# A change to a kernel

A Trainium2 kernel in raw Bass. Each change is traced through the code before it is run; then its result is given, and at the end why.

## The inputs

From the reference program:

~~~python
D_MODEL = 1024
BATCH = 1
SEQ = 2048
DEPTH = 2
N_META = 16
N_MIXERS = 2
N_CONV_LAYERS = (DEPTH + 1) // 2
N_GLA_LAYERS = DEPTH // 2
DN_ALPHA = (2 * DEPTH) ** 0.25
DN_BETA = (8 * DEPTH) ** -0.25
LN_EPS = 1e-5
RMS_EPS = 1e-6
CONV_CH = D_MODEL
CONV_TAPS = 31
CONV_IN = 3 * CONV_CH
GLA_HEADS = 4
GLA_DK = D_MODEL // 2
GLA_DV = D_MODEL
GLA_HK = GLA_DK // GLA_HEADS
GLA_HV = GLA_DV // GLA_HEADS
GLA_GATE_RANK = 16
GLA_TAU = 16.0
GLA_CHUNK = 64
GLA_IN = 2 * GLA_DK + 2 * GLA_DV + GLA_GATE_RANK
DEPTH_2 = 1
D_MIX = D_MODEL
D_ATTN = D_MIX // 2
D_POOL = D_MIX - D_ATTN
HEAD_DIM = 64
N_Q_HEADS = D_ATTN // HEAD_DIM
N_KV_HEADS = 2
Q_PER_KV = N_Q_HEADS // N_KV_HEADS
D_KV = N_KV_HEADS * HEAD_DIM
WINDOW = 128
BLOCK = 128
N_BUCKETS = 32
MAX_DISTANCE = 128
POOL_WINDOWS = (2, 4, 8, 16)
N_POOL_GROUPS = len(POOL_WINDOWS)
POOL_GROUP = D_POOL // N_POOL_GROUPS
D_IN = 2 * D_ATTN + 2 * D_KV + 2 * D_POOL
EPS = 1e-6
NEG = -1e30
_drawn_inputs = setup_inputs
def setup_inputs(seed=0):
    out = dict(first_inputs(seed))
    for name, value in second_inputs(seed + 1).items():
        if name != "x":
            out[name + "_2"] = value
    return out
def setup_inputs(seed=0):
    import zlib
    import numpy as np
    out = dict(_drawn_inputs(seed))
    spreads = {}
    factors = {'conv_b_in': 8.0,
     'conv_b_dw': 8.0,
     'conv_norm_g': 8.0,
     'conv_norm_b': 8.0,
     'conv_b_out': 2.975,
     'gla_b_a': 8.0,
     'gla_norm_g': 8.0,
     'attn_sink_2': 8.0}
    for name, (base, spread) in spreads.items():
        noise = np.random.default_rng([zlib.crc32(name.encode()), seed]).standard_normal(out[name].shape)
        drawn = base * np.exp(spread * noise) if base else spread * noise
        out[name] = __import__('jax').numpy.asarray(drawn.astype(out[name].dtype))
    for name, factor in factors.items():
        out[name] = (out[name] * factor).astype(out[name].dtype)
    return out
~~~

## The kernel

This version passes the check below. Parts that the changes do not touch are left out, as marked.

~~~python
from contextlib import ExitStack
import numpy as np
import concourse.bass as bass
from concourse import mybir
F32 = mybir.dt.float32
F16 = mybir.dt.float16
ACT = mybir.ActivationFunctionType
ALU = mybir.AluOpType
P = 128
D = 1024
KT = D // P
SEQ = 2048
META = 16
L = META + SEQ
DEPTH = 2
ALPHA = (2 * DEPTH) ** 0.25
LN_EPS = 1e-5
# ... lines 18 to 20 left out
WS = 256.0
# ... lines 22 to 26 left out
class Mem:
    def __init__(self, nc, ctx, stage):
        self.nc, self.ctx, self.stage = nc, ctx, stage
# ... lines 30 to 34 left out
    def sb(self, name, shape, dt=F32):
        return self.ctx.enter_context(self.nc.sbuf_tensor(f"{self.stage}_{name}", shape, dt))
    def ps(self, name, shape, dt=F32):
        return self.ctx.enter_context(self.nc.psum_tensor(f"{self.stage}_{name}", shape, dt))
    def sem(self, name):
        self.sems.append(self.nc.alloc_semaphore(name=f"{self.stage}_{name}"))
        return self.sems[-1]
class Ahead:
    def __init__(self, nc):
        self.nc, self.sem, self.count = nc, nc.alloc_semaphore(name="loaded_ahead"), 0
    def load(self, sp, dst, src):
        sp.dma_start(dst, src).then_inc(self.sem, 16)
        self.count += 16
def w_out_room(H):
    return H[:, :, :].rearrange("p k n -> p (k n)").bitcast(F32)[:, 0:KT * D].rearrange("p (k n) -> p k n", k=KT)
def w_out_rows(w_out):
    return w_out.rearrange("(k p) n -> p k n", p=P)
def three_pass(nc, out, w_hi, w_lo, x_hi, x_lo, first, last):
    nc.tensor.matmul(out, w_hi, x_hi, start=first, stop=False)
    nc.tensor.matmul(out, w_hi, x_lo, start=False, stop=False)
    return nc.tensor.matmul(out, w_lo, x_hi, start=False, stop=last)
def conv_mix(nc, ahead, next_w, xT, conv_w, conv_prm, gate_z, H_hi, H_lo, C):
    with ExitStack() as ctx:
        m = Mem(nc, ctx, "cm")
        NW = 3 * P
        xs = C[:, :].rearrange("p (k n) -> p k n", k=KT)
        ws = m.sb("w_stage", [P, KT * NW])
        w_hi = m.sb("w_hi", [P, 2, KT, NW], F16)
        w_lo = m.sb("w_lo", [P, 2, KT, NW], F16)
        prm = m.sb("prm", [P, KT * NPRM])
# ... lines 65 to 68 left out
        ident = m.sb("ident", [P, P])
        glu = m.sb("glu", [P, 2, HALO + L])
        sig = m.sb("sig", [P, 2, TW[0]])
        sz = m.sb("sz", [P, 2, TW[0]])
# ... lines 73 to 77 left out
        s_prm = m.sem("prm_loaded")
        s_wh = m.sem("w_hi_done")
        s_wl = m.sem("w_lo_done")
# ... lines 81 to 83 left out
        s_id, s_diag, s_pt, s_fin = m.sem("ident"), m.sem("diagonals"), m.sem("pe_taps_psum"), m.sem("pe_taps_added")
# ... lines 85 to 94 left out
        def loop(eng, step, last=None):
# ... lines 96 to 124 left out
                def split_w(j, b):
                    act.wait_ge(s_w, 16 * (j + 1))
                    nc.scalar.activation(w_hi[:, b].rearrange("p k n -> p (k n)"), ws[:, :], ACT.Copy,
                                         scale=WS).then_inc(s_wh, 1)
# ... lines 129 to 180 left out
            def _(pool):
                nc.gpsimd.memset(ident[:, :], 0.0).then_inc(s_id, 1)
                pool.wait_ge(s_id, 1)
                nc.gpsimd.affine_select(out=ident[:, :], in_=ident[:, :], compare_op=ALU.not_equal, fill=1.0, base=0,
                                        pattern=[[-1, P]], channel_multiplier=1).then_inc(s_id, 1)
# ... lines 186 to 214 left out
                def split_w(j, b):
                    dve.wait_ge(s_wh, j + 1)
                    nc.vector.scalar_tensor_tensor(out=w_lo[:, b].rearrange("p k n -> p (k n)"), in0=ws[:, :], scalar=WS,
                                                   in1=w_hi[:, b].rearrange("p k n -> p (k n)"), op0=ALU.mult,
                                                   op1=ALU.subtract).then_inc(s_wl, 1)
# ... lines 220 to 264 left out
        self.T, self.u = T, u
# ... lines 266 to 271 left out
        self.first = 0 if self.fixed and self.s == 0 else self.s * P + (META - P)
# ... lines 273 to 278 left out
NS = 1 + SEQ // P
LAST = NS - 1
GROUP = 4 * P
# ... lines 282 to 299 left out
def group_f32(M, k, T, start=None):
    c0, w = group_cols(T)
    start = c0 if start is None else start
    return span(M, start + k * L, w)
def group_split(M, k, T, first=0, n=None, start=None):
    c0, w = group_cols(T)
    start = c0 if start is None else start
    n = w if n is None else n
    M16 = M.bitcast(F16)
    return span(M16, (start + k * L) * 2 + first, n), span(M16, (start + k * L) * 2 + (w + first), n)
def row_cols(H, row, h, first=None):
    first = row.first if first is None else first
# ... lines 312 to 314 left out
def out_layer(nc, ahead, next_loads, stage, rows_in, vecs, rows_out, M, H_hi, H_lo, conv=None, pre_g=None,
              gain=None):
    g_dram, b_dram, bias_dram = vecs
    with ExitStack() as ctx:
        m = Mem(nc, ctx, stage)
        w_hi = m.sb("w_hi", [P, KT, D], F16)
        w_lo = m.sb("w_lo", [P, KT, D], F16)
        w_in = w_out_room(H_hi)
        loaded = ahead.count
        t = m.sb("rows", [P, 4, D])
        g_bc, b_bc = m.sb("g_bc", [P, D]), m.sb("b_bc", [P, D])
        bias_bc = m.sb("bias_bc", [P, D]) if bias_dram is not None else None
        pg_bc = m.sb("pre_g_bc", [P, D]) if pre_g is not None else None
        hn = m.sb("normed", [P, 2, D]) if pre_g is not None else None
        st = m.sb("bn_stats", [P, 2, 12])
        mv = m.sb("mean_var", [P, 2, 2])
        sd = m.sb("std", [P, 2, 3])
        s2 = m.sb("rms", [P, 2, 3])
        ident = m.sb("ident", [P, P])
        eps = m.sb("eps", [P, 3])
        po = [[m.ps(f"out{b}{h}", [P, 512]) for h in range(2)] for b in range(2)]
        pt = [m.ps(f"tr{h}", [P, 512]) for h in range(2)]
        LT = 2 if pre_g is None else 4
        ROUNDS = 2
        s_wh, s_wl = m.sem("w_hi_done"), m.sem("w_lo_done")
        s_vec, s_const, s_bias = m.sem("vectors_loaded"), m.sem("constants_set"), m.sem("bias_scaled")
        s_in = [m.sem(f"rows_loaded{q}") for q in range(4)]
        s_xb = m.sem("bias_added")
        s_mm = m.sem("out_psum")
        s_t = m.sem("residual_sum")
        s_bn = m.sem("bn_stats_done")
        s_mv = m.sem("mean_var_done")
        s_sd = m.sem("std_done")
        s_rs = m.sem("rstd_done")
        s_nm = m.sem("neg_mean_rstd_done")
        s_u = m.sem("normalized")
        s_g = m.sem("times_g")
        s_h = m.sem("h_done")
        s_st = [m.sem(f"h_stored{q}") for q in range(4)]
        s_tr, s_th, s_tl = m.sem("transposed"), m.sem("h_hi_done"), m.sem("h_lo_done")
# ... lines 355 to 366 left out
            prm = m.sb("norm_prm", [P, 2 * KT])
            ones = m.sb("ones_over_d", [P, P])
            rstd = m.sb("rstd", [P, GROUP])
            sl = m.sb("silu", [P, 2, GROUP])
            sz = m.sb("silu_z", [P, 2, GROUP])
            p_mu, p_e2 = m.ps("mean", [P, GROUP]), m.ps("mean_of_squares", [P, GROUP])
            c_sq, c_e2 = m.sem("c_squared"), m.sem("c_sums_added")
            c_msq, c_var, c_sd, c_rs = m.sem("c_mean_sq"), m.sem("c_var"), m.sem("c_std"), m.sem("c_rstd")
            c_d, c_n, c_sl, c_m = m.sem("c_centred"), m.sem("c_normed"), m.sem("c_silu"), m.sem("c_gated")
            c_hi, c_lo = m.sem("c_hi"), m.sem("c_lo")
# ... lines 377 to 394 left out
        with nc.Block() as block:
# ... lines 396 to 404 left out
                def load_gate(T, ks):
                    c0, w = group_cols(T)
                    for k in ks:
                        if not (is_meta(T) and k < 2):
                            sp.wait_ge(c_m, (T + 1) * KT + (k - 1))
                        z = gate_z[k]
                        sp.dma_start(sz[:, k % 2, 0:w], span(z, c0, w)).then_inc(c_sz[k % 2], 16)
# ... lines 412 to 483 left out
                def stats(T):
                    w = group_cols(T)[1]
                    act.wait_ge(c_e2, (T + 1) * KT + KT)
                    if not is_meta(T):
                        act.wait_ge(c_n, (T + 1) * KT)
                    nc.scalar.activation(rstd[:, 0:w], p_mu[:, 0:w], ACT.Square).then_inc(c_msq, 1)
                    act.wait_ge(c_var, T + 2)
                    nc.scalar.activation(rstd[:, 0:w], rstd[:, 0:w], ACT.Sqrt, bias=eps[:, 2:3]).then_inc(c_sd, 1)
# ... lines 492 to 548 left out
            def _(pe):
                def stats(T):
                    w = group_cols(T)[1]
                    for k in range(KT):
                        pe.wait_ge(s_const, NCONST)
                        if k == 0 and not is_meta(T):
                            pe.wait_ge(c_d, (T + 1) * KT)
                        nc.tensor.matmul(p_mu[:, 0:w], ones[:, :], group_f32(M, k, T), start=(k == 0), stop=(k == KT - 1))
                        pe.wait_ge(c_sq, (T + 1) * KT + (k + 1))
                        nc.tensor.matmul(p_e2[:, 0:w], ones[:, :], sl[:, k % 2, 0:w], start=(k == 0),
                                         stop=(k == KT - 1)).then_inc(c_e2, 1)
                def step(row):
                    if row.fixed and row.s == -1:
                        conv_part(stats, lambda T, ks: None, row)
                    if row.ok():
# ... lines 564 to 568 left out
                        for h in range(2):
                            for k in range(KT):
# ... lines 571 to 574 left out
                                mm = three_pass(nc, po[b][h][0:n, :], x_hi, x_lo, w_hi[:, k, cols], w_lo[:, k, cols],
# ... lines 576 to 579 left out
                    if old.ok():
                        n = old.n
                        src = t[0:n, old.r] if pre_g is None else hn[0:n, old.r % 2]
                        pe.wait_ge(s_h if pre_g is None else s_hn, old.s + 1)
                        for h in range(2):
# ... lines 585 to 587 left out
                            for q in range(4):
                                mm = nc.tensor.transpose(pt[h][:, q * P:q * P + n], src[:, (4 * h + q) * P:(4 * h + q + 1) * P],
# ... lines 590 to 593 left out
            def _(dve):
# ... lines 595 to 599 left out
                def stats(T):
                    w = group_cols(T)[1]
                    dve.wait_ge(c_e2, (T + 2) * KT)
                    dve.wait_ge(c_msq, T + 2)
                    nc.vector.tensor_tensor(rstd[:, 0:w], p_e2[:, 0:w], rstd[:, 0:w], ALU.subtract).then_inc(c_var, 1)
                    dve.wait_ge(c_sd, T + 2)
                    nc.vector.reciprocal(rstd[:, 0:w], rstd[:, 0:w]).then_inc(c_rs, 1)
                def tiles(T, ks):
# ... lines 608 to 622 left out
                    for k in ks:
                        n = (T + 1) * KT + k
                        hi, lo = group_split(M, k, T)
# ... lines 626 to 630 left out
                def step(row):
                    if row.ok():
# ... lines 633 to 638 left out
                        for h in range(2):
                            xh = x[:, h * 512:h * 512 + 512]
# ... lines 641 to 646 left out
                    if prev.ok():
                        h_ = t[0:prev.n, prev.r]
                        dve.wait_ge(s_vec, 16 * NVEC)
                        if row.ok():
                            dve.wait_ge(s_bn, 2 * row.s + 2)
                        dve.wait_ge(s_u, prev.s + 1)
                        nc.vector.tensor_tensor(h_, h_, g_bc[0:prev.n, :], ALU.mult).then_inc(s_g, 1)
                    if row.ok():
                        if not prev.ok():
                            dve.wait_ge(s_bn, 2)
                        nc.vector.bn_aggr(mv[0:n, b, :], st[0:n, b, :]).then_inc(s_mv, 1)
                        dve.wait_ge(s_sd, row.s + 1)
                        nc.vector.reciprocal(sd[0:n, b, 1:2], sd[0:n, b, 0:1]).then_inc(s_rs, 1)
                        dve.wait_ge(s_rs, row.s + 1)
                        nc.vector.scalar_tensor_tensor(out=sd[0:n, b, 2:3], in0=mv[0:n, b, 0:1], scalar=-1.0,
                                                       in1=sd[0:n, b, 1:2], op0=ALU.mult, op1=ALU.mult).then_inc(s_nm, 1)
                    if pre_g is not None:
                        o = row.plus(-3)
                        if o.ok():
                            q = o.r % 2
                            dve.wait_ge(s_sd2, o.s + 1)
                            nc.vector.reciprocal(s2[0:o.n, q, 2:3], s2[0:o.n, q, 1:2]).then_inc(s_rs2, 1)
                            dve.wait_ge(s_rs2, o.s + 1)
                            nc.vector.scalar_tensor_tensor(out=hn[0:o.n, q], in0=t[0:o.n, o.r], scalar=s2[0:o.n, q, 2:3],
                                                           in1=pg_bc[0:o.n, :], op0=ALU.mult, op1=ALU.mult).then_inc(s_hn, 1)
                    old = row.plus(-LT)
                    if old.ok():
                        for h in range(2):
                            dve.wait_ge(s_th, 2 * old.s + (h + 1))
                            nc.vector.tensor_tensor(row_cols(H_lo, old, h),
                                                    pt[h][:, :].rearrange("p (k n) -> p k n", k=4)[:, :, 0:old.n],
# ... lines 678 to 683 stand in the diff
TAU = 16.0
BLK = 32
NB = P // BLK
NG = 1 + SEQ // GROUP
NCH = 1 + SEQ // P
NPIECE = 512
QK_PIECES, VR_PIECES = KT * 2 * DK // NPIECE, KT * 2 * DV // NPIECE
PIECES = QK_PIECES + VR_PIECES
VSLOTS = 5
def spread(ap, n):
    return bass.AP(ap.tensor, ap.offset, [list(x) for x in ap.ap] + [[0, n]])
def spread_mid(ap, n):
    d = [list(x) for x in ap.ap]
    return bass.AP(ap.tensor, ap.offset, d[:-1] + [[0, n]] + d[-1:])
def chunks(G):
    return [(0, 0, META)] if G == 0 else [(4 * G - 3 + u, u * P, P) for u in range(4)]
def past(n):
    return None if isinstance(n, int) and n <= 0 else n
def gla_slot(M, i):
    first = (3 + i // 3) * L + i % 3 * NPIECE
    return M[:, first:first + NPIECE]
def gla_first_loads(M, w_heads, w_a):
    src = [w_a[:, h * NPIECE:(h + 1) * NPIECE] for h in range(2)]
    src += [w_heads[0, :, q * NPIECE:(q + 1) * NPIECE] for q in range(PIECES)]
    return [(gla_slot(M, i), x) for i, x in enumerate(src)]
def gla_mix(nc, ahead, next_w, w_heads, w_gate, M, H_hi, H_lo):
    with ExitStack() as ctx:
        m = Mem(nc, ctx, "gm")
        wqk = [m.sb("wqk_hi", [P, KT, 2 * DK], F16), m.sb("wqk_lo", [P, KT, 2 * DK], F16)]
        wvr = [m.sb("wvr_hi", [P, KT, 2 * DV], F16), m.sb("wvr_lo", [P, KT, 2 * DV], F16)]
# ... lines 714 to 732 left out
        og = m.sb("gated", [P, DV])
        ss = m.sb("o_stats", [P, 3])
        mask = m.sb("mask", [P, P])
        ident = m.sb("ident", [P, P])
        cst = m.sb("consts", [P, 3])
        zero, one, eps = cst[:, 0:1], cst[:, 1:2], cst[:, 2:3]
        loaded = ahead.count
# ... lines 740 to 745 left out
        s_wh, s_wl, s_wg = m.sem("w_hi_done"), m.sem("w_lo_done"), m.sem("gate_w_loaded")
# ... lines 747 to 751 left out
        s_lg, s_q, s_k = m.sem("logit_psum"), m.sem("q_psum"), m.sem("k_psum")
        s_x, s_ab, s_e, s_ln = m.sem("logit"), m.sem("abs"), m.sem("exp_abs"), m.sem("log1p")
        s_g, s_bm = m.sem("log_sigmoid"), m.sem("decay_rel")
        s_sc, s_sd = m.sem("scan"), m.sem("block_logs")
# ... lines 756 to 758 left out
        s_vr, s_v, s_re, s_rl, s_rg, s_rs = (m.sem("vr_psum"), m.sem("v_done"), m.sem("r_exp"), m.sem("r_log"),
# ... lines 760 to 782 left out
        def mixed(hd, c, n):
            T, u = (c - 1) // 4, (c - 1) % 4
            c0, w = group_cols(T) if c else (0, META)
# ... lines 786 to 801 left out
        def pairs(s):
            R = [(s - 1,) + c for c in chunks(s - 1)] if s >= 1 else []
            V = [(s,) + c for c in chunks(s)] if s < NG else []
# ... lines 805 to 814 left out
                def load(hd, qs):
                    for q in qs:
                        sp.wait_ge(s_wl, hd * PIECES + (2 if q < WIDE_PIECES + 2 else q + 1))
                        sp.dma_start(wst[:, q % 2, :], cols(hd, q, q + 1)).then_inc(s_w[q % 2], 16)
# ... lines 819 to 1213 left out
HD = 64
QT = D // 2 // P
BAND = 3 * P
NBLK = SEQ // P
HEADS = 2 * QT
PITCH = 4 * P
WCOLS = KT * 2 * P
def band(n):
    first, last = max(n - 1, 0), min(n + 1, NBLK - 1)
# ... lines 1223 to 1231 left out
    first = (QT + i) * L if i < 4 else (QT + i - 2) * L + WCOLS // 2
# ... lines 1233 to 1240 left out
        w = [m.sb("w_hi", [P, 2, KT, P], F16), m.sb("w_lo", [P, 2, KT, P], F16)]
        kT = m.sb("kT", [P, SEQ])
        v = m.sb("v", [P, NBLK, P])
        bias = m.sb("bias", [P, HEADS * BAND])
# ... lines 1245 to 1249 left out
        sg = m.sb("gate", [P, 2, GROUP])
        sb = m.sb("scores", [P, 2, 2, BAND])
# ... lines 1252 to 1254 left out
        og = m.sb("gated", [P, GROUP])
        mx, nm, sm, es, ri = (m.sb(x, [P, 2, 2]) for x in ("max", "neg_max", "sum", "sink_exp", "rsum"))
        ident = m.sb("ident", [P, P])
        one = m.sb("one", [P, 1])
        loaded = ahead.count
# ... lines 1260 to 1265 left out
        s_wh, s_wl = m.sem("w_hi_done"), m.sem("w_lo_done")
        s_in, s_c = m.sem("small_loaded"), m.sem("constants")
        s_bp, s_bs, s_bo, s_bias = m.sem("bias_psum"), m.sem("bias_rows"), m.sem("bias_copied"), m.sem("bias_loaded")
        s_nsk = m.sem("neg_sink")
        s_kp, s_kT, s_vp, s_v = m.sem("k_psum"), m.sem("kT_done"), m.sem("v_psum"), m.sem("v_done")
        s_q, s_g, s_qe = m.sem("q_psum"), m.sem("gate_psum"), m.sem("qT_done")
        s_ge, s_gl, s_gs, s_sg = m.sem("gate_exp"), m.sem("gate_log"), m.sem("gate_sigmoid"), m.sem("gate_silu")
        s_og, s_hi, s_lo = m.sem("gated"), m.sem("mixed_hi"), m.sem("mixed_lo")
        s_s, s_pt, s_pv, s_ot = m.sem("scores_psum"), m.sem("probsT_psum"), m.sem("o_psum"), m.sem("oT_psum")
        s_ad, s_mx, s_nm, s_ed = m.sem("biased"), m.sem("max"), m.sem("neg_max"), m.sem("sink_minus_max")
# ... lines 1276 to 1297 left out
                def load(p):
                    for h in range(2):
                        sp.wait_ge(s_wl, 2 * p + (h + 1))
                        cols = slice(h * (WCOLS // 2), (h + 1) * (WCOLS // 2))
                        src = w_tiles[p, :, cols] if isinstance(p, int) else \
                            w_tiles[bass.ds(p, 1), :, cols].rearrange("a p n -> (a p) n")
                        sp.dma_start(wst[:, h, :], src).then_inc(s_w[h], 16)
# ... lines 1305 to 1312 left out
                def tile(p, last):
                    if not last:
                        load(p + 1)
                loop(sp, tile)
            @block.gpsimd
            def _(pool):
                nc.gpsimd.memset(ident[:, :], 0.0).then_inc(s_c, 1)
                nc.gpsimd.memset(one[:, :], 1.0).then_inc(s_c, 1)
                pool.wait_ge(s_c, 2)
                nc.gpsimd.affine_select(out=ident[:, :], in_=ident[:, :], compare_op=ALU.not_equal, fill=1.0, base=0,
                                        pattern=[[-1, P]], channel_multiplier=1).then_inc(s_c, 1)
# ... lines 1324 to 1353 left out
                def gate(g, par):
                    act.wait_ge(s_g, g + 1)
                    if (x := past(g - 1)) is not None:
                        act.wait_ge(s_og, x)
                    nc.scalar.activation(sg[:, par, :], p_g[:, :], ACT.Exp, scale=-1.0 / WS).then_inc(s_ge, 1)
                    act.wait_ge(s_ge, g + 1)
                    nc.scalar.activation(sg[:, par, :], sg[:, par, :], ACT.Ln, bias=one[:, :]).then_inc(s_gl, 1)
                    act.wait_ge(s_gl, g + 1)
                    nc.scalar.activation(sg[:, par, :], sg[:, par, :], ACT.Exp, scale=-1.0).then_inc(s_gs, 1)
# ... lines 1363 to 1515 left out
                def gate(g, par):
                    dve.wait_ge(s_gs, g + 1)
                    x = sg[:, par, :]
                    nc.vector.scalar_tensor_tensor(out=x, in0=p_g[:, :], scalar=1.0 / WS, in1=x, op0=ALU.mult,
                                                   op1=ALU.mult).then_inc(s_sg, 1)
# ... lines 1521 to 1554 left out
                def gated(p, T):
                    g = p * 4 + T
                    dve.wait_ge(s_ot, 4 * g + 4)
                    dve.wait_ge(s_sg, g + 1)
                    if (x := past(g)) is not None:
                        dve.wait_ge(s_hi, x)
                        dve.wait_ge(s_lo, x)
                    nc.vector.tensor_tensor(og[:, :], p_ot[:, :], sg[:, T % 2, :], ALU.mult).then_inc(s_og, 1)
# ... lines 1563 to 1596 left out
def pool_mix(nc, ahead, next_w, w_pool_in, pool_w, pool_scale, edges, M, H_hi, H_lo):
    G = len(WINDOWS)
    NE = sum(w - 1 for w in WINDOWS)
    NT = SEQ // GROUP
    WIDE = SEQ + 2 * MARGIN
# ... lines 1602 to 1604 left out
        w = [m.sb("w_hi", [P, 2, KT, 2 * P], F16), m.sb("w_lo", [P, 2, KT, 2 * P], F16)]
        ub = m.sb("u", [P, 2, WIDE])
        sa, sc = m.sb("sums_a", [P, WIDE]), m.sb("sums_b", [P, WIDE])
        sg = m.sb("gate", [P, 2, SEQ])
        og = m.sb("gated", [P, GROUP])
        pw = m.sb("pool_w", [P, G, P])
        ps = m.sb("pool_scale", [P, G])
# ... lines 1612 to 1617 left out
        s_wh, s_wl = m.sem("w_hi_done"), m.sem("w_lo_done")
        s_in, s_c, s_ps = m.sem("small_loaded"), m.sem("constants"), m.sem("scale_done")
        s_u, s_ue, s_g = m.sem("u_psum"), m.sem("u_done"), m.sem("gate_psum")
# ... lines 1621 to 1624 left out
        loaded = ahead.count
# ... lines 1626 to 1635 left out
            def _(sp):
                sp.dma_start(pw[:, :, :], pool_w.rearrange("g c d -> c g d")).then_inc(s_in, 16)
                sp.dma_start(ps[:, :], pool_scale).then_inc(s_in, 16)
                sp.dma_start(ed[:, :], bass.AP(edges.tensor, edges.offset, [[0, P], [1, NE]])).then_inc(s_in, 16)
                for g in range(1, G):
                    for h in range(2):
                        if g >= 2:
                            sp.wait_ge(s_wl, 2 * g + h - 1)
                        sp.dma_start(wst[:, h, :], w_pool_in[g, :, h * (WCOLS // 2):(h + 1) * (WCOLS // 2)]).then_inc(s_w[h], 16)
                sp.wait_ge(s_g, NT * G)
                ahead.load(sp, w_out_room(H_hi), w_out_rows(next_w))
            @block.gpsimd
            def _(pool):
                nc.gpsimd.memset(one[:, :], 1.0).then_inc(s_c, 1)
                for side in (0, MARGIN + SEQ):
                    nc.gpsimd.memset(ub[:, :, side:side + MARGIN], 0.0).then_inc(s_c, 1)
# ... lines 1652 to 1782 left out
def final_layer(nc, ahead, post_g, rows_in, rows_out, M, H_hi):
    with ExitStack() as ctx:
        m = Mem(nc, ctx, "fo")
        w_hi, w_lo = m.sb("w_hi", [P, KT, D], F16), m.sb("w_lo", [P, KT, D], F16)
        w_in = w_out_room(H_hi)
        loaded = ahead.count
        t = m.sb("rows", [P, 2, D])
# ... lines 1790 to 1801 left out
        def rows(dram, i, first):
            return dram[first + i * P:first + (i + 1) * P, :] if isinstance(i, int) else dram[bass.ds(first + i * P, P), :]
        with nc.Block() as block:
            @block.sync
            def _(sp):
# ... lines 1807 to 1809 left out
                def tile(i, b, j=0, last=False):
                    sp.wait_ge(s_r, i + 1)
                    sp.dma_start(rows(rows_out, i, 0), t[:, b, :]).then_inc(s_out[b], 16)
                    if not last:
                        sp.wait_ge(s_out[b], 16 * j + 16)
                        sp.dma_start(t[:, b, :], rows(rows_in, i + 2, META)).then_inc(s_in[b], 16)
# ... lines 1816 to 1824 left out
            def _(pool):
                nc.gpsimd.memset(eps[:, :], EPSS).then_inc(s_c, 1)
# ... lines 1827 to 1833 left out
            def _(act):
# ... lines 1835 to 1838 left out
                def tile(i, b, j):
                    act.wait_ge(s_mm, i + 1)
                    if (v := past(i - 1)) is not None:
                        act.wait_ge(s_r, v)
                    for h in range(2):
                        nc.scalar.activation(y[:, b, h * 512:(h + 1) * 512], po[b][h][:, :], ACT.Square,
                                             accum_out=ss[:, b, h:h + 1]).then_inc(s_sq, 1)
                    act.wait_ge(s_su, i + 1)
                    nc.scalar.activation(ss[:, b, 2:3], ss[:, b, 2:3], ACT.Sqrt, scale=1.0 / D, bias=eps[:, :]).then_inc(s_rt, 1)
                body(act, tile)
            @block.tensor
            def _(pe):
                def at(T, u):
# ... lines 1852 to 1854 left out
                    for h in range(2):
                        for k in range(KT):
                            hi, lo = group_split(M, k, T, P * u, P)
# ... lines 1858 to 1860 left out
                            mm = three_pass(nc, po[u % 2][h][:, :], hi, lo, w_hi[:, k, cols], w_lo[:, k, cols], k == 0,
# ... lines 1862 to 1869 left out
            def _(dve):
                for k in range(KT):
                    dve.wait_ge(s_wh, k + 1)
                    nc.vector.scalar_tensor_tensor(out=w_lo[:, k, :], in0=w_in[:, k, :], scalar=WS, in1=w_hi[:, k, :],
                                                   op0=ALU.mult, op1=ALU.subtract).then_inc(s_wl, 1)
                dve.wait_ge(s_v, 16)
                def tile(i, b, j):
                    dve.wait_ge(s_sq, 2 * i + 2)
                    if (v := past(i - 1)) is not None:
                        dve.wait_ge(s_rs, v)
                    nc.vector.tensor_tensor(ss[:, b, 2:3], ss[:, b, 0:1], ss[:, b, 1:2], ALU.add).then_inc(s_su, 1)
                    dve.wait_ge(s_rt, i + 1)
                    nc.vector.reciprocal(ss[:, b, 3:4], ss[:, b, 2:3]).then_inc(s_rs, 1)
                    dve.wait_ge(s_rs, i + 1)
                    for h in range(2):
                        c = slice(h * 512, h * 512 + 512)
                        nc.vector.scalar_tensor_tensor(out=y[:, b, c], in0=po[b][h][:, :], scalar=ss[:, b, 3:4], in1=g_bc[:, c],
                                                       op0=ALU.mult, op1=ALU.mult).then_inc(s_y, 1)
                    dve.wait_ge(s_in[b], 16 * j + 16)
                    dve.wait_ge(s_y, 2 * i + 2)
                    nc.vector.tensor_tensor(t[:, b, :], t[:, b, :], y[:, b, :], ALU.add).then_inc(s_r, 1)
                body(dve, tile)
def program(nc, xT, x_rows, conv_w, conv_prm, norm_prm, conv_w_out, conv_b_out, ln_g, ln_b, gla_w, gla_w_a, gla_w_gate,
            gla_gain, gla_w_out, pre_g, w_kv, w_attn, onehot, rel_bias, sink, w_pool, pool_w, pool_scale, edges, w_out,
            post_g, out):
    gate_z = nc.dram_tensor("gate_z", (KT, P, L), F32, kind="Internal").ap()
    h1 = nc.dram_tensor("h1_rows", (L, D), F32, kind="Internal").ap()
    h2 = nc.dram_tensor("h2_rows", (L, D), F32, kind="Internal").ap()
    copies = nc.dram_tensor("bias_copies", (HEADS, (P + 1) * PITCH), F32, kind="Internal").ap()
    with ExitStack() as ctx:
        H_hi = ctx.enter_context(nc.sbuf_tensor("H_hi", [P, KT, L], F16))
        H_lo = ctx.enter_context(nc.sbuf_tensor("H_lo", [P, KT, L], F16))
# ... lines 1902 to 1909 stand in the diff
        attn_mix(nc, ahead, w_pool[0], w_attn, onehot, rel_bias, sink, copies, M, H_hi, H_lo)
        pool_mix(nc, ahead, w_out, w_pool, pool_w, pool_scale, edges, M, H_hi, H_lo)
        final_layer(nc, ahead, post_g, h2, out, M, H_hi)
def k_major(w):
    return w.reshape(KT, P, -1).transpose(1, 0, 2).reshape(P, -1)
def bucket_onehot():
    rel = np.arange(PITCH) - (2 * P - 1)
    n = np.abs(rel)
    nf = np.maximum(n, 1).astype(np.float32)
    large = 8 + (np.log(nf / np.float32(8)) / np.float32(np.log(16.0)) * np.float32(8)).astype(np.int32)
    bucket = np.where(rel > 0, 16, 0) + np.where(n < 8, n, np.minimum(large, 15))
    bucket = np.where(n <= P, bucket, 32)
    return (np.arange(33)[:, None] == bucket[None]).astype(np.float32)
def layout(i):
# ... lines 1924 to 1927 left out
    norm_prm = np.stack([i["conv_norm_g"][0].reshape(KT, P), i["conv_norm_b"][0].reshape(KT, P)], 1)
    q, k, v, r, a = np.split(i["gla_w_in"][0], [GH * DK, 2 * GH * DK, 2 * GH * DK + D, 2 * GH * DK + 2 * D], 1)
    part = lambda w, j, n: w[:, j * n:(j + 1) * n]
    gla_w = np.stack([np.concatenate([k_major(np.concatenate([part(q, j, DK), part(k, j, DK)], 1)),
# ... lines 1932 to 1945 left out
    return dict(
# ... lines 1947 to 1949 left out
        gla_w=gla_w, gla_w_a=w_a.reshape(P, -1), gla_w_gate=w_gate, gla_gain=i["gla_norm_g"][0].reshape(2, P).T,
# ... lines 1951 to 1969 left out
~~~

## The check

Each version is built for the chip and then run in the instruction-level simulator with its race detector on. The run must end, and the outputs must be finite and agree with the reference within bounds. A version can fail by a data race, a semaphore race, a deadlock, NaN or inf, wrong values, a read of memory that it has not written, or a refusal by the build. The simulator fills memory that was never written with NaN and refuses most reads of bytes that still belong to an earlier tile. The race detector takes semaphore waits and drains, with what follows from them, as order. Queue order serves between TensorE's matmuls and transposes, except in the row-tile case below; on another engine it does not order a compute instruction's write after an earlier compute instruction's read, whatever the distance. It also counts as data races, when nothing orders them, two engines on one PSUM bank and 32-partition quadrant, reads included; two matmuls from different row tiles of one tiling mode into one bank and quadrant; and two Pool instructions in which different Q7 cores both read or both write the same 16 partitions, the cores being counted from each operand's start partition. A wait on an engine's compute instruction covers its earlier compute instructions. Most reads of SBUF or PSUM bytes last written under another tensor's name are refused, padding included.

## Change 1, to the kernel above

~~~diff
--- before.py
+++ after.py
@@ -678,6 +678,356 @@
                                                     row_cols(H_hi, old, h), ALU.subtract).then_inc(s_tl, 1)
                     conv_part(stats, tiles2, row)
                 row_loop(dve, step, LT, ROUNDS)
+def conv_out(nc, ahead, next_loads, rows_in, vecs, rows_out, norm_prm, gate_z, M, H_hi, H_lo):
+    g_dram, b_dram, bias_dram = vecs
+    with ExitStack() as ctx:
+        m = Mem(nc, ctx, "co")
+        R = 3
+        GROUPS = ((0, META + 2 * P), (META + 2 * P, 2 * P)) + tuple((META + g * GROUP, GROUP) for g in range(1, SEQ // GROUP))
+        GROUP_OF = (0,) * 3 + (1,) * 2 + (2,) * 4 + (3,) * 4 + (4,) * 4
+        STATS = {0: 2, 3: 3, 7: 4}
+        NORMS = {0: (1, range(KT)), 1: (2, range(4)), 2: (2, range(4, 8)), 4: (3, range(4)), 5: (3, range(4, 8)),
+                 8: (4, range(4)), 9: (4, range(4, 8))}
+        UNITS = {0: (1, range(KT))}
+        UNITS.update({4 * T + u - 7: (T, range(2 * u, 2 * u + 2)) for T in (2, 3, 4) for u in range(4)})
+        w_hi = m.sb("w_hi", [P, KT, D], F16)
+        w_lo = m.sb("w_lo", [P, KT, D], F16)
+        w_in = w_out_room(H_hi)
+        loaded = ahead.count
+        t = m.sb("rows", [P, 4, D])
+        g_bc, b_bc, bias_bc = m.sb("g_bc", [P, D]), m.sb("b_bc", [P, D]), m.sb("bias_bc", [P, D])
+        st = m.sb("bn_stats", [P, 2, 12])
+        mv = m.sb("mean_var", [P, 2, 2])
+        sd = m.sb("std", [P, 2, 3])
+        eps = m.sb("eps", [P, 2])
+        ident = m.sb("ident", [P, P])
+        ones = m.sb("ones_over_d", [P, P])
+        prm = m.sb("norm_prm", [P, 2 * KT])
+        sq = m.sb("c_squares", [P, 2, GROUP])
+        sl = m.sb("silu", [P, R, GROUP])
+        sz = m.sb("silu_z", [P, R, GROUP])
+        po = [[m.ps(f"out{b}{h}", [P, 512]) for h in range(2)] for b in range(2)]
+        pt = [m.ps(f"tr{h}", [P, 512]) for h in range(2)]
+        p_mu, p_e2 = m.ps("mean", [P, GROUP]), m.ps("mean_of_squares", [P, GROUP])
+        M16 = M.bitcast(F16)
+        s_wh, s_wl = m.sem("w_hi_done"), m.sem("w_lo_done")
+        s_vec, s_bv = m.sem("vectors_loaded"), m.sem("bias_loaded")
+        s_ones, s_id, s_eps, s_bias = m.sem("ones_set"), m.sem("ident_set"), m.sem("eps_set"), m.sem("bias_scaled")
+        s_in = [m.sem(f"rows_loaded{q}") for q in range(4)]
+        s_st = [m.sem(f"h_stored{q}") for q in range(4)]
+        s_xb, s_mm, s_t, s_bn, s_mv = (m.sem("bias_added"), m.sem("out_psum"), m.sem("residual_sum"), m.sem("bn_stats_done"),
+                                       m.sem("mean_var_done"))
+        s_sd, s_rs, s_nm, s_u, s_g, s_h = (m.sem("std_done"), m.sem("rstd_done"), m.sem("neg_mean_rstd_done"), m.sem("normalized"),
+                                           m.sem("times_g"), m.sem("h_done"))
+        s_lg, s_lh = m.sem("last_times_g"), m.sem("last_h_done")
+        s_tr, s_th, s_tl = m.sem("transposed"), m.sem("h_hi_done"), m.sem("h_lo_done")
+        c_sq, c_e2 = m.sem("c_squared"), m.sem("c_sums_added")
+        c_msq, c_var, c_sd, c_rs = m.sem("c_mean_sq"), m.sem("c_var"), m.sem("c_std"), m.sem("c_rstd")
+        c_d, c_n, c_sl, c_m = m.sem("c_centred"), m.sem("c_normed"), m.sem("c_silu"), m.sem("c_gated")
+        c_hi, c_lo = m.sem("c_hi"), m.sem("c_lo")
+        c_sz = [m.sem(f"siluz_loaded{q}") for q in range(R)]
+        def n_of(s):
+            return META if s == 0 else P
+        def first_of(s):
+            return 0 if s == 0 else META + (s - 1) * P
+        def dram_rows(dram, s):
+            return dram[first_of(s):first_of(s) + n_of(s), :]
+        def tile(s):
+            return t[0:n_of(s), s % 4]
+        def c_tile(T, k):
+            return M[:, k * L + GROUPS[T][0]:k * L + sum(GROUPS[T])]
+        def c_half(T, k, lo, first=0, n=None):
+            c0, w = GROUPS[T]
+            first += 2 * (k * L + c0) + lo * w
+            return M16[:, first:first + (w if n is None else n)]
+        def units(eng, s):
+            T, ks = UNITS.get(s, (0, ()))
+            for k in ks:
+                eng(T, k)
+        def wait_h(eng, s):
+            if s == LAST:
+                eng.wait_ge(s_lh, 2)
+            else:
+                eng.wait_ge(s_h, s + 1)
+        with nc.Block() as block:
+            @block.sync
+            def _(sp):
+                def load_row(s):
+                    if s >= 4:
+                        sp.wait_ge(s_st[s % 4], 16 * (s // 4))
+                        sp.wait_ge(s_tr, 2 * (s - 4) + 2)
+                    sp.dma_start(tile(s), dram_rows(rows_in, s)).then_inc(s_in[s % 4], 16)
+                def load_gate(T, k):
+                    n, (c0, w) = T * KT + k, GROUPS[T]
+                    if n >= R:
+                        sp.wait_ge(c_m, n - R + 1)
+                    sp.dma_start(sz[:, n % R, 0:w], gate_z[k][:, c0:c0 + w]).then_inc(c_sz[n % R], 16)
+                def store_row(s):
+                    wait_h(sp, s)
+                    sp.dma_start(dram_rows(rows_out, s), tile(s)).then_inc(s_st[s % 4], 16)
+                def vector(buf, v, sem):
+                    sp.dma_start(buf[:, :], bass.AP(v.tensor, v.offset, [[0, P], [1, D]])).then_inc(sem, 16)
+                sp.dma_start(prm[:, :], norm_prm).then_inc(s_vec, 16)
+                for k in range(R):
+                    load_gate(0, k)
+                vector(bias_bc, bias_dram, s_bv)
+                for s in range(3):
+                    load_row(s)
+                for k in range(R, KT):
+                    load_gate(0, k)
+                vector(g_bc, g_dram, s_vec)
+                vector(b_bc, b_dram, s_vec)
+                for s in range(NS + 1):
+                    units(load_gate, s)
+                    if s >= 2:
+                        store_row(s - 2)
+                    if 3 <= s + 2 < NS and s + 2 < 4:
+                        load_row(s + 2)
+                    if 4 <= s + 1 < NS:
+                        load_row(s + 1)
+                    if s == LAST - 2:
+                        sp.wait_ge(s_mm, 2 * (LAST - 3))
+                        for dst, src in next_loads:
+                            ahead.load(sp, dst, src)
+                store_row(LAST)
+                for q in range(4):
+                    sp.wait_ge(s_st[q], 16 * len(range(q, NS, 4)))
+            @block.gpsimd
+            def _(pool):
+                nc.gpsimd.memset(ones[:, :], 1.0 / D).then_inc(s_ones, 1)
+                nc.gpsimd.memset(ident[:, :], 0.0).then_inc(s_id, 1)
+                pool.wait_ge(s_id, 1)
+                nc.gpsimd.affine_select(out=ident[:, :], in_=ident[:, :], compare_op=ALU.not_equal, fill=1.0, base=0,
+                                        pattern=[[-1, P]], channel_multiplier=1).then_inc(s_id, 1)
+                def add_bias(s):
+                    if s == 0:
+                        pool.wait_ge(s_bias, 1)
+                    pool.wait_ge(s_in[s % 4], 16 * (s // 4) + 16)
+                    nc.gpsimd.tensor_tensor(tile(s), tile(s), bias_bc[0:n_of(s), :], ALU.add).then_inc(s_xb, 1)
+                def gate(T, k):
+                    n, w = T * KT + k, GROUPS[T][1]
+                    pool.wait_ge(c_sl, n + 1)
+                    pool.wait_ge(c_sz[n % R], 16 * (n // R) + 16)
+                    nc.gpsimd.tensor_tensor(sl[:, n % R, 0:w], sl[:, n % R, 0:w], sz[:, n % R, 0:w], ALU.mult).then_inc(c_m, 1)
+                def low(T, k):
+                    n, w = T * KT + k, GROUPS[T][1]
+                    pool.wait_ge(c_hi, n + 1)
+                    nc.gpsimd.tensor_tensor(c_half(T, k, 1), sl[:, n % R, 0:w], c_half(T, k, 0), ALU.subtract).then_inc(c_lo, 1)
+                def gated(T, ks):
+                    for i, k in enumerate(ks):
+                        gate(T, k)
+                        if i:
+                            low(T, ks[i - 1])
+                    if len(ks):
+                        low(T, ks[-1])
+                def scale_shift(s):
+                    if s == 0:
+                        pool.wait_ge(s_vec, 16 * 3)
+                    pool.wait_ge(s_u, s + 1)
+                    nc.gpsimd.tensor_tensor(tile(s), tile(s), g_bc[0:n_of(s), :], ALU.mult).then_inc(s_g, 1)
+                    pool.wait_ge(s_g, s + 1)
+                    nc.gpsimd.tensor_tensor(tile(s), tile(s), b_bc[0:n_of(s), :], ALU.add).then_inc(s_h, 1)
+                gated(0, range(KT))
+                add_bias(0)
+                for s in range(NS):
+                    gated(*UNITS.get(s, (0, ())))
+                    if s >= 1:
+                        scale_shift(s - 1)
+                    if s + 1 < NS:
+                        add_bias(s + 1)
+            @block.scalar
+            def _(act):
+                nc.scalar.preload_act_table_set("sqrt_and_others")
+                act.wait_ge(s_eps, 2)
+                def square(T, k):
+                    if T >= 1 and k == 0:
+                        act.wait_ge(c_var, T)
+                    elif T >= 1 or k >= 2:
+                        act.wait_ge(c_e2, T * KT + k - 1)
+                    nc.scalar.activation(sq[:, k % 2, 0:GROUPS[T][1]], c_tile(T, k), ACT.Square).then_inc(c_sq, 1)
+                def mean_square(T):
+                    w = GROUPS[T][1]
+                    act.wait_ge(c_e2, T * KT + KT)
+                    nc.scalar.activation(sq[:, 0, 0:w], p_mu[:, 0:w], ACT.Square).then_inc(c_msq, 1)
+                    act.wait_ge(c_var, T + 1)
+                    nc.scalar.activation(p_e2[:, 0:w], p_e2[:, 0:w], ACT.Sqrt, bias=eps[:, 1:2]).then_inc(c_sd, 1)
+                def silu(T, k):
+                    n, w = T * KT + k, GROUPS[T][1]
+                    act.wait_ge(c_n, n + 1)
+                    if n == 0:
+                        act.wait_ge(s_vec, 16 * 3)
+                    if n >= R:
+                        act.wait_ge(c_lo, n - R + 1)
+                    nc.scalar.activation(sl[:, n % R, 0:w], c_tile(T, k), ACT.Silu, scale=prm[:, 2 * k:2 * k + 1],
+                                         bias=prm[:, 2 * k + 1:2 * k + 2]).then_inc(c_sl, 1)
+                def high(T, k):
+                    n, w = T * KT + k, GROUPS[T][1]
+                    act.wait_ge(c_m, n + 1)
+                    nc.scalar.activation(c_half(T, k, 0), sl[:, n % R, 0:w], ACT.Copy).then_inc(c_hi, 1)
+                def gated(T, ks, beside=None):
+                    for i, k in enumerate(ks):
+                        if i == 0:
+                            silu(T, k)
+                        if i + 1 < len(ks):
+                            silu(T, ks[i + 1])
+                        high(T, k)
+                        if beside:
+                            beside(k)
+                def split_w(h):
+                    for k in range(KT):
+                        c = slice(h * 512, h * 512 + 512)
+                        nc.scalar.activation(w_hi[:, k, c], w_in[:, k, c], ACT.Copy, scale=WS).then_inc(s_wh, 1)
+                def next_squares(k):
+                    for i in ((2 * k - 8, 2 * k - 7) if k >= 4 else ()):
+                        square(1, i)
+                for k in range(KT):
+                    square(0, k)
+                act.wait_ge(ahead.sem, loaded)
+                split_w(0)
+                mean_square(0)
+                act.wait_ge(s_bv, 16)
+                nc.scalar.activation(bias_bc[:, :], bias_bc[:, :], ACT.Copy, scale=1.0 / ALPHA).then_inc(s_bias, 1)
+                gated(0, range(KT), next_squares)
+                split_w(1)
+                mean_square(1)
+                for s in range(NS + 2):
+                    gated(*UNITS.get(s, (0, ())))
+                    if s >= 2:
+                        n, first = n_of(s - 2), first_of(s - 2)
+                        for h in range(2):
+                            act.wait_ge(s_tr, 2 * (s - 2) + h + 1)
+                            nc.scalar.activation(H_hi[:, 4 * h:4 * h + 4, first:first + n],
+                                                 pt[h][:, :].rearrange("p (k n) -> p k n", k=4)[:, :, 0:n], ACT.Copy).then_inc(s_th, 1)
+                    if s < NS:
+                        n, b = n_of(s), s % 2
+                        act.wait_ge(s_mv, s + 1)
+                        nc.scalar.activation(sd[0:n, b, 0:1], mv[0:n, b, 1:2], ACT.Sqrt, bias=eps[0:n, 0:1]).then_inc(s_sd, 1)
+                        act.wait_ge(s_nm, s + 1)
+                        nc.scalar.activation(tile(s), tile(s), ACT.Identity, scale=sd[0:n, b, 1:2],
+                                             bias=sd[0:n, b, 2:3]).then_inc(s_u, 1)
+                    if s in STATS:
+                        for k in range(KT):
+                            square(STATS[s], k)
+                        mean_square(STATS[s])
+            @block.tensor
+            def _(pe):
+                def stats(T):
+                    w = GROUPS[T][1]
+                    if T:
+                        pe.wait_ge(c_n, T * KT)
+                    else:
+                        pe.wait_ge(s_ones, 1)
+                    for k in range(KT):
+                        nc.tensor.matmul(p_mu[:, 0:w], ones[:, :], c_tile(T, k), start=(k == 0), stop=(k == KT - 1))
+                        pe.wait_ge(c_sq, T * KT + k + 1)
+                        nc.tensor.matmul(p_e2[:, 0:w], ones[:, :], sq[:, k % 2, 0:w], start=(k == 0),
+                                         stop=(k == KT - 1)).then_inc(c_e2, 1)
+                def transposes(s):
+                    n = n_of(s)
+                    for h in range(2):
+                        if s == LAST:
+                            pe.wait_ge(s_lh, h + 1)
+                        elif h == 0:
+                            pe.wait_ge(s_h, s + 1)
+                        if s:
+                            pe.wait_ge(s_th, 2 * s + h - 1)
+                            pe.wait_ge(s_tl, 2 * s + h - 1)
+                        for q in range(4):
+                            c = (4 * h + q) * P
+                            mm = nc.tensor.transpose(pt[h][:, q * P:q * P + n], tile(s)[:, c:c + P], ident[0:n, 0:n])
+                        mm.then_inc(s_tr, 1)
+                stats(0)
+                stats(1)
+                for s in range(NS + 2):
+                    if s < NS:
+                        T, n = GROUP_OF[s], n_of(s)
+                        pe.wait_ge(c_lo, (T + 1) * KT)
+                        for h in range(2):
+                            if s >= 2:
+                                pe.wait_ge(s_t, 2 * (s - 2) + h + 1)
+                            for k in range(KT):
+                                if s == 0:
+                                    pe.wait_ge(s_wl, h * KT + k + 1)
+                                at = first_of(s) - GROUPS[T][0]
+                                c = slice(h * 512, h * 512 + 512)
+                                mm = three_pass(nc, po[s % 2][h][0:n, :], c_half(T, k, 0, at, n), c_half(T, k, 1, at, n),
+                                                w_hi[:, k, c], w_lo[:, k, c], k == 0, k == KT - 1)
+                            mm.then_inc(s_mm, 1)
+                    if s == 2:
+                        pe.wait_ge(s_id, 2)
+                    if s >= 2:
+                        transposes(s - 2)
+                    if s in STATS:
+                        stats(STATS[s])
+            @block.vector
+            def _(dve):
+                def split_w(h):
+                    for k in range(KT):
+                        c = slice(h * 512, h * 512 + 512)
+                        dve.wait_ge(s_wh, h * KT + k + 1)
+                        nc.vector.scalar_tensor_tensor(out=w_lo[:, k, c], in0=w_in[:, k, c], scalar=WS, in1=w_hi[:, k, c],
+                                                       op0=ALU.mult, op1=ALU.subtract).then_inc(s_wl, 1)
+                def finish(T):
+                    w = GROUPS[T][1]
+                    dve.wait_ge(c_msq, T + 1)
+                    nc.vector.tensor_tensor(p_e2[:, 0:w], p_e2[:, 0:w], sq[:, 0, 0:w], ALU.subtract).then_inc(c_var, 1)
+                    dve.wait_ge(c_sd, T + 1)
+                    nc.vector.reciprocal(p_e2[:, 0:w], p_e2[:, 0:w]).then_inc(c_rs, 1)
+                def normed(T, ks):
+                    w = GROUPS[T][1]
+                    def scaled(k):
+                        dve.wait_ge(c_d, T * KT + k + 1)
+                        nc.vector.tensor_tensor(c_tile(T, k), c_tile(T, k), p_e2[:, 0:w], ALU.mult).then_inc(c_n, 1)
+                    dve.wait_ge(c_rs, T + 1)
+                    for i, k in enumerate(ks):
+                        nc.vector.tensor_tensor(c_tile(T, k), c_tile(T, k), p_mu[:, 0:w], ALU.subtract).then_inc(c_d, 1)
+                        if i:
+                            scaled(ks[i - 1])
+                    scaled(ks[-1])
+                for i, e in enumerate((LN_EPS / ALPHA ** 2, LN_EPS)):
+                    nc.vector.memset(eps[:, i:i + 1], e).then_inc(s_eps, 1)
+                split_w(0)
+                finish(0)
+                normed(0, range(KT))
+                split_w(1)
+                finish(1)
+                for s in range(NS + 2):
+                    if s in NORMS:
+                        normed(*NORMS[s])
+                    if s < NS:
+                        n, b, x = n_of(s), s % 2, tile(s)
+                        dve.wait_ge(s_xb, s + 1)
+                        for h in range(2):
+                            xh = x[:, h * 512:h * 512 + 512]
+                            dve.wait_ge(s_mm, 2 * s + h + 1)
+                            nc.vector.scalar_tensor_tensor(out=xh, in0=po[b][h][0:n, :], scalar=1.0 / (WS * ALPHA), in1=xh,
+                                                           op0=ALU.mult, op1=ALU.add).then_inc(s_t, 1)
+                        for h in range(2):
+                            dve.wait_ge(s_t, 2 * s + h + 1)
+                            nc.vector.bn_stats(st[0:n, b, 6 * h:6 * h + 6], x[:, h * 512:h * 512 + 512]).then_inc(s_bn, 1)
+                        dve.wait_ge(s_bn, 2 * s + 2)
+                        nc.vector.bn_aggr(mv[0:n, b, :], st[0:n, b, :]).then_inc(s_mv, 1)
+                        dve.wait_ge(s_sd, s + 1)
+                        nc.vector.reciprocal(sd[0:n, b, 1:2], sd[0:n, b, 0:1]).then_inc(s_rs, 1)
+                        dve.wait_ge(s_rs, s + 1)
+                        nc.vector.tensor_scalar(sd[0:n, b, 2:3], mv[0:n, b, 0:1], sd[0:n, b, 1:2], -1.0, ALU.mult,
+                                                ALU.mult).then_inc(s_nm, 1)
+                    if s == LAST:
+                        for h in range(2):
+                            c = slice(h * 512, h * 512 + 512)
+                            dve.wait_ge(s_u, NS)
+                            nc.vector.tensor_tensor(tile(LAST)[:, c], tile(LAST)[:, c], g_bc[:, c], ALU.mult).then_inc(s_lg, 1)
+                            dve.wait_ge(s_lg, h + 1)
+                            nc.vector.tensor_tensor(tile(LAST)[:, c], tile(LAST)[:, c], b_bc[:, c], ALU.add).then_inc(s_lh, 1)
+                    if s >= 2:
+                        n, first = n_of(s - 2), first_of(s - 2)
+                        for h in range(2):
+                            dve.wait_ge(s_th, 2 * (s - 2) + h + 1)
+                            nc.vector.tensor_tensor(H_lo[:, 4 * h:4 * h + 4, first:first + n],
+                                                    pt[h][:, :].rearrange("p (k n) -> p k n", k=4)[:, :, 0:n],
+                                                    H_hi[:, 4 * h:4 * h + 4, first:first + n], ALU.subtract).then_inc(s_tl, 1)
+                    if s in STATS:
+                        finish(STATS[s])
 GH = 4
 DK = D // 2 // GH
 DV = D // GH
@@ -1902,8 +2252,8 @@
         M = ctx.enter_context(nc.sbuf_tensor("mixed", [P, KT * L], F32))
         ahead = Ahead(nc)
         conv_mix(nc, ahead, conv_w_out, xT, conv_w, conv_prm, gate_z, H_hi, H_lo, M)
-        out_layer(nc, ahead, gla_first_loads(M, gla_w, gla_w_a), "co", x_rows, (ln_g[0:1], ln_b[0:1], conv_b_out), h1, M,
-                  H_hi, H_lo, conv=(norm_prm, gate_z))
+        conv_out(nc, ahead, gla_first_loads(M, gla_w, gla_w_a), x_rows, (ln_g[0:1], ln_b[0:1], conv_b_out), h1, norm_prm,
+                 gate_z, M, H_hi, H_lo)
         gla_mix(nc, ahead, gla_w_out, gla_w, gla_w_gate, M, H_hi, H_lo)
         out_layer(nc, ahead, attn_first_loads(M, w_kv, w_attn), "go", h1, (ln_g[1:2], ln_b[1:2], None), h2, M, H_hi, H_lo,
                   pre_g=pre_g, gain=gla_gain)
~~~

### Trace

1. The hunks, in order.
   - New `conv_out`, stage "co". SBUF: `w_hi`, `w_lo`, `t` (4 row slots), three vectors, `st`, `mv`, `sd`, `sq` (2 slots), `sl` and `sz` (R = 3 slots each), `prm`, `ident`, `ones`, `eps`. PSUM: `po` (4), `pt` (2), `p_mu`, `p_e2`, one bank each.
   - Its sync block loads `prm`, gates into `sz`, bias, rows, `g_bc`/`b_bc`, the next weights, and stores rows.
   - Its gpsimd block makes `ones` and `ident`, adds bias, gates, takes low halves, scales and shifts.
   - Its scalar, tensor and vector blocks hold statistics, silu, high halves, matmuls, transposes and layer norm.
   - `program` calls `conv_out` in place of `out_layer` for "co".

2. Do the group tables cover the rows? `GROUPS` is (0,272), (272,256), (528,512), (1040,512), (1552,512), ending at 2064 = L. `GROUP_OF` gives 3+2+4+4+4 = 17 rows = NS. Rows 0 to 2 end at 272, rows 3 and 4 at 528, rows 5 to 8 at 1040. `UNITS` places T=2 at s=1..4, T=3 at 5..8, T=4 at 9..12, so n = T*KT+k runs without a gap. The tables agree.

3. Does `c_half` stay in its tile? The high half starts at fp16 index 2*(k*L+c0), the low half w later, together 2w fp16 in the bytes of w fp32. The high write waits `act.wait_ge(c_m, n + 1)` and the low write `pool.wait_ge(c_hi, n + 1)`. Both follow `c_sl` n+1, the silu's read of that tile. Closed.

4. PSUM: 4 + 2 + 2 = 8 full-width fp32 tiles of 512, exactly the eight 2 KiB banks that the Trainium skill's PSUM page gives. Can stats(T) overwrite `p_mu` or `p_e2` while the vector engine still reads them? `pe.wait_ge(c_n, T * KT)` covers all eight normed tiles of group T-1; for T=2 it is 16, met by `NORMS[0]`. `finish` takes one PSUM input (`p_e2`) with `sq` in SBUF. For `po`, `s_t` at 2*(s-2)+h+1 guards the reuse; for `pt`, `s_th` and `s_tl` at 2s+h-1 do. All ordered.

5. Can act's `square` overwrite `sq[:, 0]` before `finish` reads it? `square(1,0)` waits `c_var` 1, which comes after the subtract reading `sq[:, 0]`. `square(1,2)` waits `c_e2` 9, after the matmul that read slot 0. That slot is safe.

6. Start of the run on the sync queue, waits in program order:
   - `sp.dma_start(prm[:, :], norm_prm).then_inc(s_vec, 16)`: `s_vec` reaches 16.
   - `load_gate(0, 0..2)`: n = 0, 1, 2, below R, no wait.
   - `vector(bias_bc, bias_dram, s_bv)`, on another semaphore.
   - `load_row(0..2)`: s < 4, no wait.
   - `for k in range(R, KT): load_gate(0, k)`: k = 3 gives n = 3, so `sp.wait_ge(c_m, n - R + 1)` is a wait for `c_m` 1.
   - Only after k = 7, which waits for `c_m` 5, come `vector(g_bc, g_dram, s_vec)` and `vector(b_bc, b_dram, s_vec)`, the second and third increments.

7. Who raises `c_m` to 1? Its only increment is in the gpsimd `gate`. For n = 0 that first does `pool.wait_ge(c_sl, n + 1)`, `c_sl` 1, and then `c_sz[0]` 16, which the first gate load meets. Nothing earlier in the pool program blocks: two memsets, an `s_id` 1 wait met by its own memset, and the select.

8. Who raises `c_sl` to 1? The activation in `silu(0, 0)`. Ahead of it:
   `act.wait_ge(c_n, n + 1)`
   `if n == 0: act.wait_ge(s_vec, 16 * 3)`
   The second is `s_vec` 48. Does act reach it? `s_eps` 2 comes from two memsets. The squares advance as stats(0) raises `c_e2`. `split_w(0)` follows the load made ahead, `mean_square(0)` gets `c_var` 1 from `finish(0)`, and `s_bv` 16 is issued before any `c_m` wait. `normed(0, ...)` raises `c_n` from vector work alone. So act does arrive at the 48.

9. Is there another increment of `s_vec`? The names on that semaphore are the `prm` load and the two `vector` calls, 16 each. At the stall the value is 16. The chain is: act waits for `s_vec` 48; the 32 missing come from two DMAs behind sync's wait for `c_m` 1; `c_m` 1 waits for `c_sl` 1; `c_sl` 1 comes after act's wait. The cycle has three engines and no branch out. Sync is one in-order program, so the two vector loads cannot be issued past its wait, and no schedule changes this.

10. Could the ring depth save it? With R = 3, gates 0 to 2 are loaded freely, but gate 3 needs slot 0 back, so at least one silu must have run. Eight slots would be needed for the vector DMAs to be reached without one. The question closes against the change.

11. Remaining places. The next loads wait `s_mm` 2*(LAST-3) = 26, rows 0 to 12, columns below 1552; the `gla_slot` pieces end at column 1536 of a k block, so they touch no group 4 data. On the last row the vector engine reads `g_bc` and `b_bc` with only `s_u` NS; act raises it after its own `s_vec` 48, so those reads would be ordered. `wait_h(LAST)` and `transposes(LAST)` use `s_lh`, two increments. Before act overwrites `H_hi`, `s_tr` follows `s_mm`, which follows `s_wl` 16, so `w_in` is no longer read. `conv_out`'s SBUF tensors with `H_hi`, `H_lo` and `M` come to about 211,200 bytes a partition, within the about 208 KiB usable.

12. Weighing: no race, bank conflict or unwritten read appears in the work before the stall. The cycle through `s_vec` 48, `c_m` 1 and `c_sl` 1 is certain on every schedule and lies in the first gated tile, before row 0 reaches its matmul. The forecast is that instructions wait on one another for ever.

Verdict before the run: it deadlocks (chance of passing: 3 in 100).

### Result

The version deadlocked.

~~~text
DeadlockException: Deadlock detected!
simulate(): machine quiescent with 57 timeline(s) still parked — deadlock:
  core 0 I-3064: parked on SemWait { wait: SyncWait { sync_type: semaphore, id: 142, ant_name: Some("co_c_gated"), wait_mode: sem_ge_imm, wait_value: Some(1), wait_reg: None }, receive_overhead_ns: 0 }
  core 0 I-3241: parked on SemWait { wait: SyncWait { sync_type: semaphore, id: 141, ant_name: Some("co_c_silu"), wait_mode: sem_ge_imm, wait_value: Some(1), wait_reg: None }, receive_overhead_ns: 8 }
  core 0 I-3575: parked on SemWait { wait: SyncWait { sync_type: semaphore, id: 103, ant_name: Some("co_vectors_loaded"), wait_mode: sem_ge_imm, wait_value: Some(48), wait_reg: None }, receive_overhead_ns: 8 }
  core 0 I-4025: parked on SemWait { wait: SyncWait { sync_type: semaphore, id: 133, ant_name: Some("co_c_squared"), wait_mode: sem_ge_imm, wait_value: Some(9), wait_reg: None }, receive_overhead_ns: 29 }
[cut]
~~~

## Trying a fix

Steps 6 to 9 found it. I-3575 is act's wait for co_vectors_loaded 48 in `silu(0, 0)`, I-3064 is sync's wait for co_c_gated 1, I-3241 is the pool's for co_c_silu 1. I-4025, PE at co_c_squared 9, merely follows. The repair must issue both vector loads before sync's first `c_m` wait.

~~~diff
--- before.py
+++ after.py
@@ -774,8 +774,8 @@
                 for s in range(3):
                     load_row(s)
+                vector(g_bc, g_dram, s_vec)
+                vector(b_bc, b_dram, s_vec)
                 for k in range(R, KT):
                     load_gate(0, k)
-                vector(g_bc, g_dram, s_vec)
-                vector(b_bc, b_dram, s_vec)
                 for s in range(NS + 1):
                     units(load_gate, s)
~~~

The `prm`, `g_bc` and `b_bc` loads now stand ahead of every wait on sync, so `s_vec` reaches 48 without `c_sl`. Counts and buffers stay the same, and the full count still covers all three loads for act and pool. The R = 3 rotation then runs: `silu(0, 3)` needs `c_lo` 1, which needs only `c_hi` 1 and two gates. The remaining risk is a fault in the row loop that the stall hid; its printed waits close when recounted. Chance of passing: 85 in 100.

The patched version passed the check.

The pass confirms the cure in the simulator: both vector loads are issued before sync's first `c_m` wait. It was not run on a chip. No wait is added, but gates 3 to 7 are now issued after `g_bc` and `b_bc`, and `silu(0, 0)` still waits for these two, which it does not read. The cause's "must issue both vector loads" is too strong: a semaphore for `prm` alone, awaited there, would also break the cycle.

## Why change 1 failed

The rule comes from the code: each engine block runs its waits in order, so a load that stands behind a wait cannot supply what that wait itself depends on. Of the three loads on `s_vec`, `silu` reads only `prm`, yet it waits for all. How the old `out_layer` ordered its vector and gate loads stands in left-out lines. A chip would hang too; the Trainium skill's page on debugging hangs lists unsatisfiable semaphore waits as a cause (not run).

The trace in hindsight. The forecast before the run was right, and steps 6 to 9 decided it. Step 10 rightly tests whether the three slots could break the cycle. Step 11 saw that the last row's reads of `g_bc` and `b_bc` have no `s_vec` wait of their own and are ordered through act's 48; the patched version keeps that wait, so this order stands. The step did not mention a second path: pool's `s_vec` wait in `scale_shift(0)` comes before the last row's `add_bias`, which the vector engine awaits on `s_xb`. The build got as far as simulation, so space was no obstacle. The failing run stopped too early to settle the races closed in steps 3 to 5, but the patched version keeps those lines unchanged and passed.

To carry over. When loads are placed among waits on one queue, as around a slot ring, check for every wait on those loads that each load it counts is issued before the issuing queue blocks on a wait that only the waiter's later work can meet. If such a wait is narrowed instead, list the engines that had their order through it.
